# Sum of squares for the last output norm moved to accumulating DMAs, with the vector and GpSimd order around the output pairs rearranged

A Trainium2 kernel in raw Bass, reviewed for correctness before it was run.

## The reference

~~~python
import math
import jax
import jax.numpy as jnp
from jax import lax
import numpy as np
D_MODEL = 2048
BATCH = 1
SEQ = 512
DEPTH = 2
CHUNK = 64
N_MEM = 256
N_EVEN = (DEPTH + 1) // 2
N_ODD = DEPTH // 2
EPS = 1e-6
A_HEADS = 8
A_HEAD_DIM = 128
A_WIDTH = A_HEADS * A_HEAD_DIM
A_CONV = 4
B_HEADS = 8
B_QK_DIM = 64
B_QK_WIDTH = B_HEADS * 2 * B_QK_DIM
B_V_DIM = 2 * B_QK_DIM
B_WIDTH = B_HEADS * B_V_DIM
Q_BLOCK = 128
ROPE_THETA = 10000.0
C_WIDTH = D_MODEL
C_CONV = 3
M_HEADS = 4
M_HEAD_DIM = 128
M_WIDTH = M_HEADS * M_HEAD_DIM
AB_SIZES = (3 * A_WIDTH, A_WIDTH, A_HEADS, A_HEADS, B_QK_WIDTH, B_QK_WIDTH, B_WIDTH, B_WIDTH)
AB_IN = 4 * A_WIDTH + 2 * A_HEADS + 2 * B_QK_WIDTH + 2 * B_WIDTH
AB_OUT = A_WIDTH + B_WIDTH
kernel_name = 'hybrid_gdn_diffattn_shortconv_trunk'
def rms_norm(x, gain):
    xf = x.astype(jnp.float32)
    y = xf * lax.rsqrt(jnp.mean(xf * xf, axis=-1, keepdims=True) + EPS)
    return (y * gain.astype(jnp.float32)).astype(x.dtype)
def l2_normalize(x):
    xf = x.astype(jnp.float32)
    return (xf * lax.rsqrt(jnp.sum(xf * xf, axis=-1, keepdims=True) + EPS)).astype(x.dtype)
def split_sizes(t, sizes):
    return jnp.split(t, np.cumsum(sizes)[:-1].tolist(), axis=-1)
def causal_depthwise_conv(u, w):
    k = w.shape[0]
    return lax.conv_general_dilated(u, w[:, None, :].astype(u.dtype), window_strides=(1,),
                                    padding=[(k - 1, 0)], dimension_numbers=('NWC', 'WIO', 'NWC'),
                                    feature_group_count=u.shape[-1])
def rope_tables(seq, dim):
    inv_freq = ROPE_THETA ** (-jnp.arange(0, dim, 2, dtype=jnp.float32) / dim)
    ang = jnp.arange(seq, dtype=jnp.float32)[:, None] * inv_freq[None, :]
    return jnp.cos(ang), jnp.sin(ang)
def apply_rope(t, cos, sin):
    tf = t.astype(jnp.float32)
    t1, t2 = jnp.split(tf, 2, axis=-1)
    c = cos[None, :, None, None, :]
    s = sin[None, :, None, None, :]
    return jnp.concatenate([t1 * c - t2 * s, t2 * c + t1 * s], axis=-1).astype(t.dtype)
def lambda_init(layer):
    return 0.8 - 0.6 * math.exp(-0.3 * layer)
def gated_delta_rule(q, k, v, g, beta):
    bsz, seq, heads, dk = q.shape
    dv = v.shape[-1]
    n = seq // CHUNK
    f32 = jnp.float32
    def chunks(t):
        t = t.astype(f32).reshape((bsz, n, CHUNK, heads) + t.shape[3:])
        return jnp.moveaxis(t, 3, 1)
    q = chunks(q) * (dk ** -0.5)
    k = chunks(k)
    v = chunks(v)
    g = chunks(g)
    beta = chunks(beta)
    decay = jnp.cumsum(g, axis=-1)
    tril = jnp.tril(jnp.ones((CHUNK, CHUNK), dtype=bool))
    strict = jnp.tril(jnp.ones((CHUNK, CHUNK), dtype=bool), -1)
    diff = decay[..., :, None] - decay[..., None, :]
    gamma = jnp.where(tril, jnp.exp(jnp.where(tril, diff, 0.0)), 0.0)
    k_beta = k * beta[..., None]
    n_mat = jnp.where(strict, jnp.einsum('bhnid,bhnjd->bhnij', k_beta, k) * gamma, 0.0)
    eye = jnp.eye(CHUNK, dtype=f32)
    rhs = jnp.concatenate([v * beta[..., None], k_beta * jnp.exp(decay)[..., None]], axis=-1)
    sol = lax.linalg.triangular_solve(eye + n_mat, rhs, left_side=True, lower=True, unit_diagonal=True)
    u, w = sol[..., :dv], sol[..., dv:]
    qk = jnp.where(tril, jnp.einsum('bhnid,bhnjd->bhnij', q, k) * gamma, 0.0)
    q_dec = q * jnp.exp(decay)[..., None]
    k_dec = k * jnp.exp(decay[..., -1:] - decay)[..., None]
    chunk_decay = jnp.exp(decay[..., -1])
    def step(state, xs):
        qk_i, qd_i, kd_i, u_i, w_i, cd_i = xs
        v_new = u_i - jnp.einsum('bhcd,bhde->bhce', w_i, state)
        o = jnp.einsum('bhcd,bhde->bhce', qd_i, state) + jnp.einsum('bhij,bhje->bhie', qk_i, v_new)
        state = state * cd_i[..., None, None] + jnp.einsum('bhcd,bhce->bhde', kd_i, v_new)
        return state, o
    xs = tuple(jnp.moveaxis(t, 2, 0) for t in (qk, q_dec, k_dec, u, w, chunk_decay))
    state0 = jnp.zeros((bsz, heads, dk, dv), f32)
    _, o = lax.scan(step, state0, xs)
    return jnp.transpose(o, (1, 0, 3, 2, 4)).reshape(bsz, seq, heads, dv)
def differential_attention(q, k, v, lam):
    bsz, seq = q.shape[:2]
    nqb = seq // Q_BLOCK
    scale = B_QK_DIM ** -0.5
    qb = jnp.transpose(q.reshape(bsz, nqb, Q_BLOCK, B_HEADS, 2, B_QK_DIM), (1, 0, 3, 4, 2, 5))
    kt = jnp.transpose(k, (0, 2, 3, 1, 4))
    vt = jnp.transpose(v, (0, 2, 1, 3)).astype(jnp.float32)
    key_chunk = jnp.arange(seq) // CHUNK
    def one_block(args):
        blk, q_blk = args
        s = jnp.einsum('bhmqd,bhmkd->bhmqk', q_blk, kt, preferred_element_type=jnp.float32) * scale
        q_chunk = (blk * Q_BLOCK + jnp.arange(Q_BLOCK)) // CHUNK
        allowed = key_chunk[None, :] <= q_chunk[:, None]
        p = jax.nn.softmax(jnp.where(allowed, s, -jnp.inf), axis=-1)
        a = p[:, :, 0] - lam * p[:, :, 1]
        return jnp.einsum('bhqk,bhkd->bhqd', a, vt)
    o = lax.map(one_block, (jnp.arange(nqb), qb))
    return jnp.transpose(o, (1, 0, 3, 2, 4)).reshape(bsz, seq, B_HEADS, B_V_DIM)
def ab_mixer(h, w_in, conv_w, a_log, dt_bias, a_norm, lam_params, b_norm, w_out, lam_init, cos, sin):
    bsz, seq, _ = h.shape
    qkv_a, z_a, b_a, g_a, q_b, k_b, v_b, z_b = split_sizes(h @ w_in, AB_SIZES)
    qkv_a = jax.nn.silu(causal_depthwise_conv(qkv_a, conv_w))
    q_a, k_a, v_a = jnp.split(qkv_a, 3, axis=-1)
    a_heads = lambda t: t.reshape(bsz, seq, A_HEADS, A_HEAD_DIM)
    q_a = l2_normalize(a_heads(q_a))
    k_a = l2_normalize(a_heads(k_a))
    beta = jax.nn.sigmoid(b_a.astype(jnp.float32))
    log_decay = -jnp.exp(a_log.astype(jnp.float32)) * jax.nn.softplus(g_a.astype(jnp.float32) + dt_bias.astype(jnp.float32))
    o_a = gated_delta_rule(q_a, k_a, a_heads(v_a), log_decay, beta).astype(h.dtype)
    y_a = rms_norm(o_a, a_norm) * jax.nn.silu(a_heads(z_a))
    q_b = apply_rope(q_b.reshape(bsz, seq, B_HEADS, 2, B_QK_DIM), cos, sin)
    k_b = apply_rope(k_b.reshape(bsz, seq, B_HEADS, 2, B_QK_DIM), cos, sin)
    lp = lam_params.astype(jnp.float32)
    lam = jnp.exp(jnp.sum(lp[0] * lp[1])) - jnp.exp(jnp.sum(lp[2] * lp[3])) + lam_init
    o_b = differential_attention(q_b, k_b, v_b.reshape(bsz, seq, B_HEADS, B_V_DIM), lam).astype(h.dtype)
    y_b = rms_norm(o_b, b_norm) * (1.0 - lam_init) * jax.nn.silu(z_b.reshape(bsz, seq, B_HEADS, B_V_DIM))
    y = jnp.concatenate([y_a.reshape(bsz, seq, A_WIDTH), y_b.reshape(bsz, seq, B_WIDTH)], axis=-1)
    return y @ w_out
def conv_mixer(h, w_in, conv_w, w_out):
    u, b_gate, c_gate, z = jnp.split(h @ w_in, 4, axis=-1)
    y = b_gate * causal_depthwise_conv(c_gate * u, conv_w)
    return (y * jax.nn.silu(z)) @ w_out
def memory_cross_attention(h, mem_h, w_q, w_kv, w_o):
    bsz, seq, _ = h.shape
    n_mem = mem_h.shape[1]
    q, z = jnp.split(h @ w_q, 2, axis=-1)
    k, v = jnp.split(mem_h @ w_kv, 2, axis=-1)
    q = q.reshape(bsz, seq, M_HEADS, M_HEAD_DIM)
    k = k.reshape(bsz, n_mem, M_HEADS, M_HEAD_DIM)
    v = v.reshape(bsz, n_mem, M_HEADS, M_HEAD_DIM)
    s = jnp.einsum('bshd,bmhd->bhsm', q, k, preferred_element_type=jnp.float32) * (M_HEAD_DIM ** -0.5)
    p = jax.nn.softmax(s, axis=-1)
    o = jnp.einsum('bhsm,bmhd->bshd', p.astype(v.dtype), v).reshape(bsz, seq, M_WIDTH)
    return (o * jax.nn.silu(z)) @ w_o
def setup_inputs(seed: int = 0) -> dict:
    key = jax.random.key(seed)
    ks = jax.random.split(key, 22)
    f32 = jnp.float32
    def normal(k, shape, scale):
        return jax.random.normal(k, shape, f32) * scale
    def gain(k, shape):
        return 1.0 + normal(k, shape, 0.05)
    dt = jnp.exp(jax.random.uniform(ks[10], (N_EVEN, A_HEADS), f32, math.log(1e-3), math.log(1e-1)))
    return {
        'x': normal(ks[0], (BATCH, SEQ, D_MODEL), 1.0),
        'mem': normal(ks[1], (BATCH, N_MEM, D_MODEL), 1.0),
        'norm_pre': gain(ks[2], (DEPTH, D_MODEL)),
        'norm_post': gain(ks[3], (DEPTH, D_MODEL)),
        'xattn_norm_pre': gain(ks[4], (DEPTH, D_MODEL)),
        'xattn_norm_post': gain(ks[5], (DEPTH, D_MODEL)),
        'mem_norm': gain(ks[6], (DEPTH, D_MODEL)),
        'ab_w_in': normal(ks[7], (N_EVEN, D_MODEL, AB_IN), D_MODEL ** -0.5),
        'a_conv': normal(ks[8], (N_EVEN, A_CONV, 3 * A_WIDTH), A_CONV ** -0.5),
        'a_A_log': jnp.log(jax.random.uniform(ks[9], (N_EVEN, A_HEADS), f32, 1.0, 16.0)),
        'a_dt_bias': jnp.log(jnp.expm1(dt)),
        'a_out_norm': gain(ks[11], (N_EVEN, A_HEAD_DIM)),
        'b_lambda': normal(ks[12], (N_EVEN, 4, B_QK_DIM), 0.1),
        'b_out_norm': gain(ks[13], (N_EVEN, B_V_DIM)),
        'ab_w_out': normal(ks[14], (N_EVEN, AB_OUT, D_MODEL), AB_OUT ** -0.5),
        'c_w_in': normal(ks[15], (N_ODD, D_MODEL, 4 * C_WIDTH), D_MODEL ** -0.5),
        'c_conv': normal(ks[16], (N_ODD, C_CONV, C_WIDTH), C_CONV ** -0.5),
        'c_w_out': normal(ks[17], (N_ODD, C_WIDTH, D_MODEL), C_WIDTH ** -0.5),
        'm_w_q': normal(ks[18], (DEPTH, D_MODEL, 2 * M_WIDTH), D_MODEL ** -0.5),
        'm_w_kv': normal(ks[19], (DEPTH, D_MODEL, 2 * M_WIDTH), D_MODEL ** -0.5),
        'm_w_o': normal(ks[20], (DEPTH, M_WIDTH, D_MODEL), M_WIDTH ** -0.5),
    }
def reference(x, mem, norm_pre, norm_post, xattn_norm_pre, xattn_norm_post, mem_norm,
              ab_w_in, a_conv, a_A_log, a_dt_bias, a_out_norm, b_lambda, b_out_norm, ab_w_out,
              c_w_in, c_conv, c_w_out, m_w_q, m_w_kv, m_w_o):
    cos, sin = rope_tables(x.shape[1], B_QK_DIM)
    for layer in range(DEPTH):
        h = rms_norm(x, norm_pre[layer])
        if layer % 2 == 0:
            e = layer // 2
            y = ab_mixer(h, ab_w_in[e], a_conv[e], a_A_log[e], a_dt_bias[e], a_out_norm[e],
                         b_lambda[e], b_out_norm[e], ab_w_out[e], lambda_init(layer), cos, sin)
        else:
            o = layer // 2
            y = conv_mixer(h, c_w_in[o], c_conv[o], c_w_out[o])
        x = x + rms_norm(y, norm_post[layer])
        h = rms_norm(x, xattn_norm_pre[layer])
        m = rms_norm(mem, mem_norm[layer])
        y = memory_cross_attention(h, m, m_w_q[layer], m_w_kv[layer], m_w_o[layer])
        x = x + rms_norm(y, xattn_norm_post[layer])
    return x
_drawn_inputs = setup_inputs
def setup_inputs(seed=0):
    import zlib
    import numpy as np
    out = dict(_drawn_inputs(seed))
    spreads = {}
    factors = {}
    for name, (base, spread) in spreads.items():
        noise = np.random.default_rng([zlib.crc32(name.encode()), seed]).standard_normal(out[name].shape)
        drawn = base * np.exp(spread * noise) if base else spread * noise
        out[name] = jnp.asarray(drawn.astype(out[name].dtype))
    for name, factor in factors.items():
        out[name] = (out[name] * factor).astype(out[name].dtype)
    return out
~~~

## The kernel before

This version passed the check below.

Parts that the change does not touch are left out, as marked.

~~~python
import concourse.bass as bass
import concourse.mybir as mybir
import math
from contextlib import ExitStack
import numpy as np
F32, F32R = mybir.dt.float32, mybir.dt.float32r
ALU, ACT, AX = mybir.AluOpType, mybir.ActivationFunctionType, mybir.AxisListType
P = 128
T, D, MEM = 512, 2048, 256
KT = D // P
TT = T // P
EPS = 1e-6
HEADS, HD = 8, 128
QK = 64
MH = 4
CH = 64
LAM_INIT = 0.8 - 0.6 * math.exp(0.0)
AB_B = 4 * 1024 + 2 * HEADS
RAW_SLOTS, SPLIT_SLOTS = 4, 4
CW = 4 * 256
NEG = -1e30
BASE = 16
LEVELS = (16,)
AB_ITERS = 8
C_AB, P_AB = 0, 0
C_KV, P_KV = C_AB + 16 * AB_ITERS, P_AB + 4 * AB_ITERS
# ... lines 27 to 29 left out
C_C, P_C = C_O0 + 8, P_O0 + 8
# ... lines 31 to 33 left out
CHUNKS = C_O1 + 8
CONST = {}
# ... lines 36 to 40 left out
CONST_W = _at
RESIDENT_W = CONST["cos"][0]
PARAM = {}
# ... lines 44 to 49 left out
PARAM_W = _at
class Steps:
    def __init__(self, sem, book):
        self.sem, self.book, self.n, self.i = sem, book, 0, 0
    def round(self, i):
# ... lines 55 to 65 left out
D_HOPS = (["tr", "dk", "qb", "e1", "e2", "vb", "e5"] + [f"{x}{s}" for s in (4, 5) for x in ("p", "y")]
          + ["uw"] + [f"{x}{c}" for c in range(T // CH) for x in ("r", "s")] + ["ft"])
B_HOPS = ["vt"]
# ... lines 69 to 71 left out
C_HOPS = ["s0"] + [x for h in range(MH - 1) for x in (f"t{h}", f"s{h + 1}", f"o{h}")] + [f"t{MH - 1}", f"o{MH - 1}"]
# ... lines 73 to 83 left out
D_PLACES = {"tr": 2, "dk": 7, "qb": 4, "e1": 0, "e2": 4, "vb": 5, "e5": 5, "p": 1, "y4": 3, "y5": 2, "uw": 1, "r0": 2,
            "r": 1, "s0": 2, "s2": 2, "s4": 2, "s6": 2, "s": 1, "s7": 4}
B_REPLY = {"vt": 1.2, "a": 0.8, "a00": 2.0, "a10": 2.0, "b": 1.2, "b03": 1.8, "b13": 1.8, "f": 0.6}
D_SLOTS, B_SLOTS = placed(D_HOPS, 1, D_PLACES), weighted(B_HOPS, 18, 63, B_REPLY)
C_PLACES = {"s0": 5, "t": 0, "s": 2, "o": 2, "t3": 2}
C_SLOTS = placed(C_HOPS, 42, C_PLACES)
LAST_UNITS = ([(f, t) for f in (0, 1) for t in range(TT)] + [(f, t) for f in (2, 3) for t in (0, 1)]
              + [(f, t) for t in (2, 3) for f in (2, 3)])
MEM_TURNS = (2, 7, 8, 9, 10, 11, 12, 13)
TURN_Q, TURN_K = 3, 7
SPLIT_BEHIND = (9, 13)
AHEAD = 2
ACT_AHEAD, VECTOR_AHEAD = (1, 6, 7, 11, 12), (5, 8, 9, 13, 14)
# ... lines 97 to 103 left out
START_SPLITS = {(0, 0): 0, (0, 1): 1, (1, 1): 2, (1, 3): 3, (2, 1): 4, (2, 3): 5, (3, 1): 6, (3, 3): 7}
# ... lines 105 to 112 left out
S_ORDER = ("A11", "S3", "S1", "A12", "S2", "S4", "A22")
S_BANK, S_FRESH = (0, 1, 2, 0, 1, 2, 1), (0, 1, 2, 5)
S_PAIRS, OUT_PAIRS = 28, 6
S_CHUNKS = 7 * S_PAIRS
S_ALL = 7 * (S_PAIRS + OUT_PAIRS)
S_SLOTS = 3
HT = T // 2
OUT1_TILES = (8, 0, 4, 12)
OUT1_ORDER = (8, 9, 10, 11, 0, 1, 2, 3, 4, 5, 6, 7, 12, 13, 14, 15)
KEPT_Y = 8
SUMS_AT, HIGHS_AT, LOWS_AT = {9: 0, 13: 1}, {10: 0, 13: 1}, {11: 0, 14: 1}
def run_of(q):
    return (0, S_PAIRS, C_C) if q < S_PAIRS else (S_PAIRS, S_PAIRS + OUT_PAIRS, C_OUT1 - 8)
def s_slot(i):
    return (i + 2) % S_SLOTS
# ... lines 128 to 131 left out
def build(nc, books, dram):
    ctx = ExitStack()
    with ctx:
        sb = lambda name, width, dt=F32: ctx.enter_context(nc.sbuf_tensor(name, [P, width], dt))
        sem = lambda name: ctx.enter_context(nc.semaphore(name))
        steps = lambda name: Steps(sem(name), books.setdefault(name, {}))
        X = sb("residual", KT * T)
        X_at = nc.sbuf_base - 4 * KT * T
# ... lines 140 to 160 left out
        acc = [ctx.enter_context(nc.psum_tensor(f"acc{n}", [P, T], F32)) for n in range(4)]
        m01 = ctx.enter_context(nc.psum_tensor("m01", [P, 2, T], F32))
        m23 = ctx.enter_context(nc.psum_tensor("m23", [P, 2, T], F32))
        M = [m01[:, 0, :], m01[:, 1, :], m23[:, 0, :], m23[:, 1, :]]
# ... lines 165 to 215 left out
        mem_in_sb = work[:, kv_at:kv_at + KT * MEM]
        Y, acc_sq, cq, cz = wk(KT * T, 0), wk(T), wk(MH * T), wk(MH * T)
        assert wk.end <= kv_at
        sqt, rs_sq = cq[:, 0:2 * T], acc_sq
        cp, cpt = Y[:, 0:2 * T], Y[:, 2 * T:4 * T]
        zt = lambda h: Y[:, (4 + h) * T:(5 + h) * T]
# ... lines 222 to 232 left out
        s_raw = {"r0": (raw[:, 0:CW], raw[:, CW:2 * CW]), "r2": (raw[:, 2 * CW:3 * CW], raw[:, 3 * CW:4 * CW]),
                 "r1": (mv[:, 0:CW], raw_a12[:, :]), "r3": (mk[:, 0:CW], mk[:, 0:CW])}
        s_s3 = lambda q: raw[:, CW:2 * CW] if q in (0, S_PAIRS) else raw_s3[:, :]
        home = {"A11": "r0", "S2": "r0", "S1": "r2", "A12": "r1", "S4": "r1", "A22": "r3"}
        s_source = lambda q, name: s_s3(q) if name == "S3" else s_raw[home[name]][q % 2]
# ... lines 238 to 241 left out
        fourths_out = lambda b: Y[:, 4 * T:6 * T].rearrange("p (k n) -> p k n", n=HT) if b else four(Y, 8, 0)
        sq_out = lambda k: (Y[:, (14 + k % 2) * T:(15 + k % 2) * T] if k < 12 else cq[:, (k % 2) * T:(k % 2 + 1) * T])
        out_corner = lambda n, f, h: Y[:, (2 * n + f) * T + h * HT:(2 * n + f) * T + (h + 1) * HT]
        corner = lambda q, f, h: corner_of(q % 4, f, h) if q < S_PAIRS else out_corner(q - S_PAIRS + 2, f, h)
        before_first, before_second, before_third = (lambda b, k=k, t=t: four(t, 4 * b + k, 1) for k, t in ((0, X), (8, X), (0, Y)))
        def moving(q, pos, kt):
            if pos in (1, 2, 4):
                third = turned_y if q < S_PAIRS else turned_o
                tile_, k = ((third, kt), (turned_x, kt), (turned_x, kt + 8))[(1, 2, 4).index(pos)]
                both = tile_[:, k * T:(k + 1) * T].rearrange("p (a n) -> p a n", a=2)
# ... lines 252 to 268 left out
        xt = lambda k: X[:, bass.ds(k * T, T)]
        yt = lambda k: Y[:, bass.ds(k * T, T)]
        mem_k = lambda k: mem_in_sb[:, k * MEM:(k + 1) * MEM]
        mem_h = lambda H, l, k: H[:, l * KT * MEM + k * MEM:l * KT * MEM + (k + 1) * MEM]
        mkt = lambda l, h: mk[:, (l * MH + h) * MEM:(l * MH + h + 1) * MEM]
        params_in, consts_in, tables_in, gate_in, reloaded, out_done = (
            sem(n) for n in ("params_in", "consts_in", "tables_in", "gate_in", "reloaded", "out_done"))
        gain_in = sem("gain_in")
        x_in, mem_in = [sem(f"x_in{k}") for k in range(KT)], [sem(f"mem_in{g}") for g in range(4)]
        raw_in = [sem(f"raw_in{n}") for n in range(RAW_SLOTS)]
        hi_ready, lo_ready, chunk_used = sem("hi_ready"), sem("lo_ready"), sem("chunk_used")
        acc_free = sem("acc_free")
        blocks_out, blocks_in, inverse_out, inverse_in = (sem(n) for n in ("blocks_out", "blocks_in", "inverse_out", "inverse_in"))
        const_set = sem("const_set")
        decay_out, decay_in = sem("decay_out"), sem("decay_in")
        s_in = {(r, n): sem(f"wino_{r}_{n}_in") for r in ("r0", "r1", "r2") for n in range(2)}
        a22_in, s3_in = sem("wino_a22_in"), sem("wino_s3_in")
        s_sum = {name: sem(f"wino_{name}_summed") for name in ("S1", "S2", "S3", "S4")}
        s_hi, s_lo, s_used = (sem(f"wino_{n}") for n in ("hi", "lo", "used"))
        s_p1, s_p7, s_c11, s_ev = (sem(f"wino_{n}") for n in ("p1", "p7", "c11", "evacuated"))
        turn_scaled, turn_in, turn_hi, turn_lo = (sem(f"turned_{n}") for n in ("scaled", "sums", "hi", "lo"))
        x_kept, y_kept, x_back, x_back2 = (sem(n) for n in ("x_kept", "y_kept", "x_back", "x_back2"))
        y_back = [sem(f"y_back{k}") for k in range(KEPT_Y)]
        SM, SA, SV, SG = steps("start_mm"), steps("start_act"), steps("start_vec"), steps("start_pool")
        EA, EV = steps("evac_act"), steps("evac_vec")
        GM, GA, GV, GG = steps("delta_mm"), steps("delta_act"), steps("delta_vec"), steps("delta_pool")
        BM, BA, BV, BG = steps("attn_mm"), steps("attn_act"), steps("attn_vec"), steps("attn_pool")
        MM, MA, MV, MG = steps("mem_mm"), steps("mem_act"), steps("mem_vec"), steps("mem_pool")
        OA, OG = steps("outproj_act"), steps("outproj_pool")
        ZA, ZV = steps("split_act"), steps("split_vec")
        NM, NA, NV, NG = steps("norm_mm"), steps("norm_act"), steps("norm_vec"), steps("norm_pool")
        CM, CA, CV = steps("cross_mm"), steps("cross_act"), steps("cross_vec")
        VA, VV = steps("conv_act"), steps("conv_vec")
        TA, TV = steps("z_act"), steps("z_vec")
        WA, WV = steps("wino_act"), steps("wino_vec")
        YA, YV = steps("last_in_act"), steps("last_in_vec")
        FM, FA, FV, FG = steps("final_mm"), steps("final_act"), steps("final_vec"), steps("final_pool")
        block = ctx.enter_context(nc.Block())
        LAYERS_Q, LAYERS_O, P_Q, P_O = (C_Q0, C_Q1), (C_O0, C_O1), (P_Q0, P_Q1), (P_O0, P_O1)
        @block.sync
        def _(sp):
            sp.dma_start(par[:, :], dram["parameters"]).then_inc(params_in, 16)
            def load(w, block, g, n=0):
# ... lines 312 to 320 left out
            def ab_loads(like, n=0):
                block = 4 * ((16 + like - 4 if like >= 4 else like) + n)
                for j, sec in enumerate((3072, 0, 1024, 2048)):
                    if like == 0 and j < 2:
                        continue
                    if like == 5 and j == 3:
                        sp.wait_ge(*GA("end", 3))
# ... lines 328 to 395 left out
            for c in range(16):
                j, kt0 = opening_chunk(c)
                load(dram["c_w_in"], 32 * conv_sections[j] + kt0 // 4, C_C + c)
                if c in (9, 11):
                    for k in range(8 * (c // 11), 8 * (c // 11) + 8):
                        sp.wait_ge(*(NG(f"x{k}", 1) if k > 1 else NV(f"x{k}", 1)))
                        sp.dma_start(dram["x_kept"][k], xt(k)).then_inc(x_kept, 16)
            def s_load(q, at, home_, sem_):
                if q < S_PAIRS:
                    w, block = dram["c_w_in"], 4 * (8 * conv_sections[q % 4] + q // 4 + 1) + at
                else:
                    w, block = dram["c_w_out"], 4 * (q - S_PAIRS + 2) + at
                sp.dma_start(home_, w[P * block:P * (block + 1), :]).then_inc(sem_, 16)
            def s_loads(q):
# ... lines 410 to 442 left out
            def after_pairs(end, c):
                q = end - 2 + c % 2
                sp.wait_ge(s_lo, 7 * q + (5 if c < 2 else 3))
                sp.wait_ge(s_sum["S4" if c < 2 else "S2"], q + 1)
            for q in range(S_PAIRS):
                s_loads(q)
                n = q // 4
                if q % 4 == 2 and n < 4:
                    sp.wait_ge(*WV("y", n))
                    sp.dma_start(dram["y_kept"][2 * n:2 * n + 2].rearrange("k p n -> p k n"),
                                 y_at(n).rearrange("p (k n) -> p k n", k=2)).then_inc(y_kept, 16)
            for n in range(2):
                for c in (0, 2, 1, 3) if n == 0 else range(4):
                    if n == 0:
                        after_pairs(S_PAIRS, c)
                    load(dram["c_w_out"], 4 * n + OUT1_TILES[c] // 4, C_OUT1 + 4 * n + c)
                    if (n, c) == (0, 2):
                        sp.wait_ge(s_used, 7 * (S_PAIRS - 1) + 2)
                        sp.wait_ge(y_kept, 16 * 4)
                        for k in range(KEPT_Y):
                            sp.dma_start(y_tile(k), dram["y_kept"][k]).then_inc(y_back[k], 16)
            for q in range(S_PAIRS, S_PAIRS + OUT_PAIRS):
                s_loads(q)
            for c in (0, 2, 1, 3):
                j, kt0 = opening_chunk(c)
                after_pairs(S_PAIRS + OUT_PAIRS, c)
                load(dram["m_w_q"], 16 + 4 * j + kt0 // 4, C_Q1 + c)
                if c == 2:
                    sp.wait_ge(x_kept, 16 * KT)
                    sp.wait_ge(s_used, S_ALL - 7 + 3)
                    for k in range(8):
                        sp.dma_start(xt(k), dram["x_kept"][k]).then_inc(x_back, 16)
            sp.wait_ge(s_used, S_ALL - 7 + 5)
            for k in range(8, KT):
                sp.dma_start(xt(k), dram["x_kept"][k]).then_inc(x_back2, 16)
            sp.wait_ge(s_lo, S_ALL)
            sp.wait_ge(*CM("o3", 0))
            for n, home in enumerate((mk, mv)):
# ... lines 481 to 489 left out
        def _(act):
# ... lines 491 to 755 left out
            def out_square(r, n, pair):
                for j in range(2):
                    final = (n, j) == (7, 1)
                    act.wait_ge(*((chunk_used, done_at(pair)) if final else (acc_free, 2 * pair + j + 1)))
                    if n:
                        act.wait_ge(*OG(f"a{2 * n + j - 2}", r))
                    act.activation(sqt[:, j * T:(j + 1) * T], bank(pair, j) if final else yt(2 * n + j), ACT.Square)\
                        .then_inc(*OA.did(f"s{2 * n + j}"))
# ... lines 764 to 773 left out
            def norm(r):
# ... lines 775 to 777 left out
                for k in range(KT):
# ... lines 779 to 782 left out
                    act.activation(yt(k), xt(k), ACT.Square).then_inc(*NA.did(f"sq{k}"))
                    split_ahead(split, ACT_AHEAD, k, (C_Q0, C_C, C_Q1)[r])
            def cross(l):
                CA.round(l)
# ... lines 787 to 855 left out
            def scaled(kt):
                act.wait_ge(x_kept, 16 * KT)
                act.wait_ge(*NV("lo15", 1))
                for k in (kt, kt + 8):
# ... lines 860 to 881 left out
            conv_first()
            def product_copy(i, ready):
                q, pos = divmod(i, 7)
                if pos == 1:
# ... lines 886 to 899 left out
            def wino_group(n):
                r = n - 1
                WA.round(r)
                for s in range(28):
# ... lines 904 to 908 left out
                    else:
                        ready = [WV("cu" if j == 0 else "conv", r - 1) if r else (acc_free, 2 * (P_C + 4))]
                    product_copy(i, ready)
                    if i and i + 2 < S_CHUNKS:
                        s_split(i + 2)
                    if n == 1 and s in (1, 2):
# ... lines 915 to 923 left out
                    if n == 7 and s >= 26:
                        act.wait_ge(s_used, S_CHUNKS - 2 + s - 26)
                        split(C_OUT1 + s - 26)
            for n in range(1, 8):
                wino_group(n)
            def last_input(first, end):
                for k in OUT1_ORDER[first:end]:
                    if k >= KEPT_Y:
                        act.wait_ge(s_used, S_CHUNKS - 1)
                        act.wait_ge(*WV("y", k // 2))
                    else:
                        act.wait_ge(s_used, S_CHUNKS)
                        act.wait_ge(y_back[k], 16)
                    act.activation(H_hi[:, k * T:(k + 1) * T], y_tile(k), ACT.Copy).then_inc(*YA.did(f"hi{k}"))
# ... lines 938 to 942 left out
            last_input(8, 12)
            split(C_OUT1 + 3)
            last_input(12, 16)
            def turned_high_out(b, n):
                if n == 0:
                    act.wait_ge(turn_in, 8 + 4 * b + 2)
                    to, of = four(turned_x, 4 * b, 0), before_first(b)
                elif n == 1:
                    act.wait_ge(turn_in, 8 + 4 * b + 3)
                    to, of = four(turned_x, 4 * b + 8, 0), before_second(b)
                elif n == 2:
                    act.wait_ge(turn_in, 8 + 4 * b + 1)
                    to, of = four(turned_o, 4 * b, 0), four(third_out, 4 * b, 1)
                else:
                    act.wait_ge(turn_in, 16)
                    act.wait_ge(chunk_used, C_OUT1 + 8)
                    to, of = four(H_hi, 4 * b, 1), fourths_out(b)
                act.activation(to, of, ACT.Copy, scale=-1.0 if n == 1 else 1.0).then_inc(turn_hi, 1)
            def out_squares(k, ready):
                act.wait_ge(*ready)
                if k > 1:
                    act.wait_ge(*OG(f"a{k - 2}", 2))
                act.activation(sq_out(k), yt(k), ACT.Square).then_inc(*OA.did(f"s{k}"))
            def wino_out():
                OA.round(2)
                split(C_OUT1 + 4)
                for n in (2, 0, 1):
                    turned_high_out(0, n)
                split(C_OUT1 + 5)
                split(C_OUT1 + 6)
                for n in (2, 0, 1):
                    turned_high_out(1, n)
                act.wait_ge(turn_in, 16)
                for k in (0, 1):
                    out_squares(k, (acc_free, 2 * P_OUT1 + k + 1))
                split(C_OUT1 + 7)
                for i in range(S_CHUNKS, S_CHUNKS + S_SLOTS):
                    s_split(i)
                for i in range(S_CHUNKS, S_ALL):
                    q, pos = divmod(i, 7)
                    n = q - S_PAIRS + 2
                    product_copy(i, [(turn_lo, 16)] + ([OG("a11", 2)] if n == 7 else []))
                    if i > S_CHUNKS and i + 2 < S_ALL:
                        s_split(i + 2)
                    if n == 2 and pos in (1, 2):
                        turned_high_out(pos - 1, 3)
                    if pos in (2, 3):
                        k = 2 * n - 4 + pos
                        if n == 7 and pos == 2:
                            act.wait_ge(s_used, S_ALL - 7 + 2)
                        out_squares(k, (acc_free, 2 * (P_OUT1 + 2)) if n == 2 else (s_ev, evacs(q - 1, "C21")))
                    if i >= S_ALL - 2:
                        act.wait_ge(s_used, i)
                        split(C_Q1 + i - S_ALL + 2)
                q = S_PAIRS + OUT_PAIRS - 1
                out_squares(14, (s_ev, evacs(q, "C12")))
                out_squares(15, (s_ev, evacs(q, "C21")))
                act.wait_ge(s_used, S_ALL)
                split(C_Q1 + 2)
            wino_out()
            norm(2)
            cross(1)
            def last_projection():
                for u, (f, t) in enumerate(LAST_UNITS):
# ... lines 1007 to 1010 left out
                    if u > 1:
                        pf, pt = LAST_UNITS[u - 2]
                        act.wait_ge(*FA(f"s{pf}{pt}"))
                    act.activation(sqt[:, (u % 2) * T:(u % 2 + 1) * T], acc[u % 4][:, :], ACT.Square,
                                   accum_out=square_sums[:, 4 * t + f:4 * t + f + 1]).then_inc(*FA.did(f"s{f}{t}"))
                    for k in (2 * u, 2 * u + 1) if u < 8 else ():
# ... lines 1017 to 1023 left out
        def _(pe):
# ... lines 1025 to 1083 left out
            def delta(name, i):
# ... lines 1085 to 1117 left out
                elif name[0] == "p":
# ... lines 1119 to 1125 left out
                    for h, t, a in hta if name == "p4" else quarters:
                        if name == "p4":
                            last = pe.matmul(corner(m01, h, t, a), c_t[ra(a), oa(h, t, a)], inv[ra(a), oa(h, t, a)],
                                             start=True, stop=True)
                            continue
                        up, lo = slice(CH * a, CH * a + 32), slice(CH * a + 32, CH * a + CH)
                        w = slice(0, CH) if (h, t, a) == (0, 0, 0) else lo
# ... lines 1133 to 1135 left out
                elif name[0] == "y":
# ... lines 1137 to 1141 left out
                    for h, t, a in hta if name == "y4" else quarters:
                        if name == "y4":
                            last = pe.matmul(corner(m01, h, t, a), prod[ra(a), oa(h, t, a)], inv_t[ra(a), oa(h, t, a)],
                                             start=True, stop=True)
                            continue
                        up, lo = slice(CH * a, CH * a + 32), slice(CH * a + 32, CH * a + CH)
                        w = slice(0, CH) if (h, t, a) == (0, 0, 0) else up
# ... lines 1149 to 1298 left out
            def last_chunk(g, pair, kt0, last_kt, r):
# ... lines 1300 to 1303 left out
                for j in range(2):
# ... lines 1305 to 1315 left out
                    if j == int(last_kt < KT - 1):
                        pe.wait_ge(*OG("a13", r))
                        ss_part(acc_sq, True, False)
            def two_chunks(g, pair, ready):
# ... lines 1320 to 1346 left out
            def norm(r):
                pe.wait_ge(*OA("s14", r))
                ss_part(sqt[:, 0:T], False, False)
                pe.wait_ge(*OA("s15", r))
                ss_part(sqt[:, T:2 * T], False, True).then_inc(*NM.did("ss"))
                pe.wait_ge(*NG("pow", r))
                rows(lambda t: M[1][:, t * P:(t + 1) * P], lambda t: powed[:, t:t + 1], TT).then_inc(*NM.did("rows"))
            def opening(r, c0, p0):
                high = lambda kt: NA(f"hi{kt}", r) if kt > 1 else NV(f"hi{kt}", r)
                pe.wait_ge(acc_free, 2 * p0)
                for q in range(4):
                    pe.wait_ge(lo_ready, c0 + 2 * q + 2)
                    for k in range(4):
# ... lines 1360 to 1363 left out
                        if kt == KT - 1:
                            pe.wait_ge(*NV(f"lo{kt}", r))
                            for n, j in ((0, 0), (0, 1), (1, 0), (1, 1)):
# ... lines 1367 to 1370 left out
                                if j == 1:
                                    last.then_inc(chunk_used, 1)
                            continue
                        for n, j in ((0, 0), (0, 1), (1, 0), (1, 1)):
                            o = at_(n, j)
# ... lines 1376 to 1384 left out
            def next_rms(r, c, k):
                if (c, k) == (9, 3):
                    pe.wait_ge(*NV("sum", r))
                    for t in range(TT):
                        last = pe.matmul(M[0][:, t:t + 1], acc_sq[:, t * P:(t + 1) * P], ones, start=True, stop=True)
                    last.then_inc(*NM.did("ss2"))
                if (c, k) == (10, 1):
# ... lines 1392 to 1478 left out
            def wino_product(q, pos):
# ... lines 1480 to 1494 left out
                for kt in range(8):
                    turned = 8 * (q // S_PAIRS)
                    if q == first and pos in (1, 2, 4):
                        pe.wait_ge(turn_lo, turned + 3 * (kt // 4) + (1, 2, 4).index(pos) + 1)
                    elif q == first and pos == 6:
                        pe.wait_ge(turn_lo, turned + 6 + kt // 4 + 1)
                    o = s * CW + kt * P
                    pe.matmul(out.rearrange("p (a n) -> p a n", a=2), w_hi[:, o:o + P], moving(q, pos, kt)[0],
                              start=kt == 0 and pos in S_FRESH, stop=False, skip_group_check=True)
                pe.wait_ge(s_lo, i + 1)
                for kt in range(8):
                    o = s * CW + kt * P
                    last = pe.matmul(high_half(out), w_lo[:, o:o + P], moving(q, pos, kt)[1], start=False, stop=kt == 7,
                                     skip_group_check=True)
                last.then_inc(s_used, 1)
            for q in range(S_PAIRS):
                for pos in range(7):
                    wino_product(q, pos)
            NM.round(2)
            for n in range(2):
                for c in range(4):
                    chunk(C_OUT1 + 4 * n + c, P_OUT1 + n, OUT1_TILES[c], KT - 1,
                          ready=(lambda kt: YV(f"lo{kt}")) if n == 0 else None, first_kt=OUT1_TILES[0])
            for q in range(S_PAIRS, S_PAIRS + OUT_PAIRS):
                for pos in range(7):
                    wino_product(q, pos)
            pe.wait_ge(*OG("a13", 2))
            ss_part(acc_sq, True, False).then_inc(*NM.did("last0"))
            norm(2)
            cross(1, 2)
            last_projection()
        @block.vector
        def _(dve):
            TTO, STT, TS = dve.tensor_tensor, dve.scalar_tensor_tensor, dve.tensor_scalar
            is_split = set()
            def split(g, n=0):
                if isinstance(n, int):
                    g, n = g + 16 * n, 0
                    if g >= CHUNKS or g in is_split:
                        return
                    is_split.add(g)
                c, s = g % RAW_SLOTS, g % SPLIT_SLOTS
                dve.wait_ge(hi_ready, 16 * n + g + 1)
                TTO(w_lo[:, s * CW:(s + 1) * CW], raw[:, c * CW:(c + 1) * CW],
                    w_hi[:, s * CW:(s + 1) * CW].bitcast(F32), ALU.subtract).then_inc(lo_ready, 1)
            dve.wait_ge(params_in, 16)
            def start_low(k):
                dve.wait_ge(*SA(f"hi{k}"))
# ... lines 1543 to 1945 left out
            def norm(r):
# ... lines 1947 to 1975 left out
                if r == 2:
                    dve.wait_ge(x_back, 16 * 8)
                whole(0)
                scaled(1)
# ... lines 1980 to 2174 left out
            def turned_low(b):
                for n in (2, 0, 1):
# ... lines 2177 to 2179 left out
                    STT(out=four(home_, k, 1), in0=of, scalar=-1.0 if n == 1 else 1.0,
                        in1=four(home_, k, 0).bitcast(F32), op0=ALU.mult, op1=ALU.subtract).then_inc(turn_lo, 1)
            def fourth_low(b):
                dve.wait_ge(turn_hi, 6 + b + 1)
                TTO(four(H_lo, 4 * b, 1), fourths(b), four(H_hi, 4 * b, 1).bitcast(F32), ALU.subtract).then_inc(turn_lo, 1)
            def conv_first():
                for c in range(16):
# ... lines 2187 to 2285 left out
            def wino_group(n):
                r = n - 1
                WV.round(r)
                for s in range(28):
                    i = 28 * r + s
                    if i:
                        evacuate_product((i - 1) // 7, (i - 1) % 7)
                    if i and i + 2 < S_CHUNKS:
                        s_split(i + 2)
                    q, pos = divmod(i, 7)
# ... lines 2296 to 2310 left out
            last_input(0, 4)
            evacuate_product(S_PAIRS - 1, 6)
            WV.round(7)
            finish(7, 1)
# ... lines 2315 to 2322 left out
            def turned_sums_out(b):
                (low0, low1), (high0, high1) = ([four(Y, 4 * b + k, h) for h in range(2)] for k in (0, 8))
                dve.wait_ge(s_used, S_CHUNKS)
                for k in range(4 * b, 4 * b + 4):
                    dve.wait_ge(y_back[k], 16)
# ... lines 2328 to 2333 left out
            def turned_low_out(b):
                for n in (2, 0, 1):
# ... lines 2336 to 2339 left out
                        dve.wait_ge(turn_in, 8 + 4 * b + 4)
                    STT(out=four(home_, k, 1), in0=of, scalar=-1.0 if n == 1 else 1.0,
                        in1=four(home_, k, 0).bitcast(F32), op0=ALU.mult, op1=ALU.subtract).then_inc(turn_lo, 1)
            def fourth_low_out(b):
                dve.wait_ge(turn_hi, 14 + b + 1)
                TTO(four(H_lo, 4 * b, 1), fourths_out(b), four(H_hi, 4 * b, 1).bitcast(F32), ALU.subtract).then_inc(turn_lo, 1)
            def take_out(n):
                dve.wait_ge(chunk_used, done_at(P_OUT1 + n))
                for j in range(2):
                    dve.tensor_copy(yt(2 * n + j), bank(P_OUT1 + n, j)).then_inc(acc_free, 1)
            def wino_out():
                turned_sums_out(0)
                split(C_OUT1 + 5)
                take_out(0)
                turned_sums_out(1)
                split(C_OUT1 + 6)
                turned_low_out(0)
                split(C_OUT1 + 7)
                turned_low_out(1)
                for i in range(S_CHUNKS, S_CHUNKS + S_SLOTS):
                    s_split(i)
                take_out(1)
                for i in range(S_CHUNKS, S_ALL):
                    if i > S_CHUNKS:
                        evacuate_product((i - 1) // 7, (i - 1) % 7)
                        if i + 2 < S_ALL:
                            s_split(i + 2)
                    q, pos = divmod(i, 7)
                    if pos in (0, 2):
                        weight_sum(q, ("S2", "S4")[pos // 2])
                    if q == S_PAIRS and pos in (1, 2):
                        fourth_low_out(pos - 1)
                    if i >= S_ALL - 2:
                        split(C_Q1 + i - S_ALL + 2)
                evacuate_product(S_PAIRS + OUT_PAIRS - 1, 6)
                split(C_Q1 + 2)
            wino_out()
            norm(2)
            cross(1, 2)
            last_projection()
        @block.gpsimd
        def _(pool):
            def power(src, dst, n):
                return pool.tensor_tensor(dst[:, 0:n], src[:, 0:n], minus_half[:, 0:n], ALU.pow)
            pool.memset(minus_half, -0.5).then_inc(const_set, 1)
            pool.memset(half, 0.5).then_inc(const_set, 1)
            pool.wait_ge(const_set, 2)
            for k in range(1, KT):
                pool.wait_ge(*SA(f"sq{k}"))
                if k > 1:
                    pool.wait_ge(*SG.last())
                pool.tensor_tensor(sq_sum, sq_sum if k > 1 else sq_in[:, 0:T], sq_in[:, k * T:(k + 1) * T], ALU.add)\
                    .then_inc(*SG.did("sum"))
            pool.wait_ge(*SV("stat"))
            power(stat, powed, 4).then_inc(*SG.did("pow"))
            def delta(i):
                GG.round(i)
# ... lines 2397 to 2422 left out
            for i in range(4):
                attention_pair(i)
            def wino_sums(q):
                w, block = ((dram["c_w_in"], 4 * (8 * (0, 2, 1, 3)[q % 4] + q // 4 + 1)) if q < S_PAIRS else
                            (dram["c_w_out"], 4 * (q - S_PAIRS + 2)))
                quarter = lambda at_: w[P * (block + at_):P * (block + at_ + 1), :]
                if q:
                    pool.wait_ge(s_sum["S3"], 16 * q)
                    pool.wait_ge(s_sum["S1"], 16 * q)
                pool.wait_ge(s3_in, 16 * (q + 1))
                pool.dma_start(s_s3(q), quarter(0), accum_op=ALU.add).then_inc(s_sum["S3"], 16)
                pool.wait_ge(s_in["r2", q % 2], 16 * (q // 2 + 1))
                pool.dma_start(s_raw["r2"][q % 2], quarter(3), accum_op=ALU.add).then_inc(s_sum["S1"], 16)
            for r in range(3):
                OG.round(r)
                NG.round(r)
                if r == 0:
                    pool.wait_ge(reloaded, 16 * KT)
                elif r == 2:
                    pool.wait_ge(*WV("cb", 6))
                else:
                    pool.wait_ge(*NM("ss2", r - 1))
                pool.memset(acc_sq, 0.0).then_inc(*OG.did())
                for k in range(KT - 2):
                    if r == 2 and k >= 2 and k % 2 == 0 and k // 2 <= OUT_PAIRS:
                        wino_sums(S_PAIRS + k // 2 - 1)
                    pool.wait_ge(*OA(f"s{k}", r))
                    pool.wait_ge(*OG.last())
                    pool.tensor_tensor(acc_sq, acc_sq, sq_out(k) if r == 2 else sqt[:, (k % 2) * T:(k % 2 + 1) * T], ALU.add)\
                        .then_inc(*OG.did(f"a{k}"))
                pool.wait_ge(*NV("stat", r))
                power(stat, powed, 4).then_inc(*NG.did("pow"))
                for k in range(KT):
                    if k < 2:
                        continue
                    pool.wait_ge(*NV(f"y{k}", r))
                    if r == 2 and k in (2, 8):
                        pool.wait_ge(*((x_back, 16 * 8) if k == 2 else (x_back2, 16 * 8)))
                    pool.tensor_tensor(xt(k), xt(k), yt(k), ALU.add).then_inc(*NG.did(f"x{k}"))
                pool.wait_ge(*NV("stat2", r))
                power(stat, powed, 4).then_inc(*NG.did("pow2"))
                if r == 1:
                    for q in range(S_PAIRS):
                        wino_sums(q)
            for t in range(TT):
                pool.wait_ge(*FV(f"stat{t}"))
                pool.tensor_tensor(powed[:, t:t + 1], stat[:, t:t + 1], minus_half[:, 0:1], ALU.pow).then_inc(*FG.did(f"pow{t}"))
            pool.wait_ge(*FA("y33"))
            y4 = token_y(3, 3).rearrange("p (k n) -> p k n", n=P)
            pool.tensor_tensor(y4, y4, token_x(3, 3), ALU.add).then_inc(*FG.did("z33"))
def done_at(pair):
    for p0, c0, n, per in ((P_O1, C_O1, 8, 1), (P_Q1, C_Q1, 4, 4), (P_OUT1, C_OUT1, 2, 4), (P_C, C_C, 32, 4),
                           (P_O0, C_O0, 8, 1), (P_OUT0, C_OUT0, 12, 4), (P_KV + 5, C_KV + 24, 1, 8), (P_KV + 3, C_KV + 16, 2, 4),
                           (P_KV + 2, C_KV + 8, 1, 8), (P_AB, C_AB, 34, 4)):
        if not isinstance(pair, int) or pair >= p0:
            return c0 + per * (pair - p0 + 1)
def shape_constants():
# ... lines 2480 to 2496 left out
    put("cos", np.tile(np.cos(angle), (4, 1)))
    put("sin", np.concatenate([-np.sin(angle), np.sin(angle)] * 2, axis=0))
    return c
def kernel(x, mem, norm_pre, norm_post, xattn_norm_pre, xattn_norm_post, mem_norm, ab_w_in, a_conv, a_A_log,
# ... lines 2501 to 2527 left out
    for final in (False, True):
        nc = bacc.Bacc("TRN2", target_bir_lowering=False, num_devices=1, dynamic_dma_scratch_size=1024)
        dram = {n: nc.dram_tensor("in_" + n, a.shape, F32, kind="ExternalInput").ap() for n, a in arrays.items()}
        dram["out"] = nc.dram_tensor("out", (T, D), F32, kind="ExternalOutput").ap()
        dram["blocks"] = nc.dram_tensor("diagonal_blocks", (64, BASE * BASE), F32, kind="Internal").ap()
        dram["decays"] = nc.dram_tensor("decay_rows", (4 * HEADS, P), F32, kind="Internal").ap()
        dram["x_kept"] = nc.dram_tensor("residual_kept", (KT, P, T), F32, kind="Internal").ap()
        dram["y_kept"] = nc.dram_tensor("conv_kept", (KEPT_Y, P, T), F32, kind="Internal").ap()
        dram["inverses"] = nc.dram_tensor("block_inverses", (BASE, 64 * BASE), F32, kind="Internal").ap()
# ... lines 2537 to 2540 left out
~~~

## The change

In round 2, the running sum of squares for the post-norm no longer uses GpSimd `tensor_tensor` adds. Each square tile is added into `acc_sq` by a GpSimd-issued accumulating DMA, counted on a new semaphore `sq_added`. Weight sums for the output pairs are issued one pair earlier. On the vector engine, `take_out(1)` moves behind the first `weight_sum`, and the first `C_Q1` low splits move to the end, so that pair evacuations are not held up.

~~~diff
--- before.py
+++ after.py
@@ -286,9 +286,9 @@
         s_sum = {name: sem(f"wino_{name}_summed") for name in ("S1", "S2", "S3", "S4")}
         s_hi, s_lo, s_used = (sem(f"wino_{n}") for n in ("hi", "lo", "used"))
         s_p1, s_p7, s_c11, s_ev = (sem(f"wino_{n}") for n in ("p1", "p7", "c11", "evacuated"))
         turn_scaled, turn_in, turn_hi, turn_lo = (sem(f"turned_{n}") for n in ("scaled", "sums", "hi", "lo"))
-        x_kept, y_kept, x_back, x_back2 = (sem(n) for n in ("x_kept", "y_kept", "x_back", "x_back2"))
+        x_kept, y_kept, x_back, x_back2, sq_added = (sem(n) for n in ("x_kept", "y_kept", "x_back", "x_back2", "squares_added"))
         y_back = [sem(f"y_back{k}") for k in range(KEPT_Y)]
         SM, SA, SV, SG = steps("start_mm"), steps("start_act"), steps("start_vec"), steps("start_pool")
         EA, EV = steps("evac_act"), steps("evac_vec")
         GM, GA, GV, GG = steps("delta_mm"), steps("delta_act"), steps("delta_vec"), steps("delta_pool")
@@ -960,9 +960,9 @@
                 act.activation(to, of, ACT.Copy, scale=-1.0 if n == 1 else 1.0).then_inc(turn_hi, 1)
             def out_squares(k, ready):
                 act.wait_ge(*ready)
                 if k > 1:
-                    act.wait_ge(*OG(f"a{k - 2}", 2))
+                    act.wait_ge(sq_added, 16 * (k - 1))
                 act.activation(sq_out(k), yt(k), ACT.Square).then_inc(*OA.did(f"s{k}"))
             def wino_out():
                 OA.round(2)
                 split(C_OUT1 + 4)
@@ -980,9 +980,9 @@
                     s_split(i)
                 for i in range(S_CHUNKS, S_ALL):
                     q, pos = divmod(i, 7)
                     n = q - S_PAIRS + 2
-                    product_copy(i, [(turn_lo, 16)] + ([OG("a11", 2)] if n == 7 else []))
+                    product_copy(i, [(turn_lo, 16)] + ([(sq_added, 16 * 12)] if n == 7 else []))
                     if i > S_CHUNKS and i + 2 < S_ALL:
                         s_split(i + 2)
                     if n == 2 and pos in (1, 2):
                         turned_high_out(pos - 1, 3)
@@ -1517,9 +1517,9 @@
                           ready=(lambda kt: YV(f"lo{kt}")) if n == 0 else None, first_kt=OUT1_TILES[0])
             for q in range(S_PAIRS, S_PAIRS + OUT_PAIRS):
                 for pos in range(7):
                     wino_product(q, pos)
-            pe.wait_ge(*OG("a13", 2))
+            pe.wait_ge(sq_added, 16 * 14)
             ss_part(acc_sq, True, False).then_inc(*NM.did("last0"))
             norm(2)
             cross(1, 2)
             last_projection()
@@ -2357,22 +2357,23 @@
                 split(C_OUT1 + 7)
                 turned_low_out(1)
                 for i in range(S_CHUNKS, S_CHUNKS + S_SLOTS):
                     s_split(i)
-                take_out(1)
                 for i in range(S_CHUNKS, S_ALL):
                     if i > S_CHUNKS:
                         evacuate_product((i - 1) // 7, (i - 1) % 7)
                         if i + 2 < S_ALL:
                             s_split(i + 2)
                     q, pos = divmod(i, 7)
                     if pos in (0, 2):
                         weight_sum(q, ("S2", "S4")[pos // 2])
+                    if i == S_CHUNKS:
+                        take_out(1)
                     if q == S_PAIRS and pos in (1, 2):
                         fourth_low_out(pos - 1)
-                    if i >= S_ALL - 2:
-                        split(C_Q1 + i - S_ALL + 2)
+                split(C_Q1)
                 evacuate_product(S_PAIRS + OUT_PAIRS - 1, 6)
+                split(C_Q1 + 1)
                 split(C_Q1 + 2)
             wino_out()
             norm(2)
             cross(1, 2)
@@ -2443,13 +2444,22 @@
                 else:
                     pool.wait_ge(*NM("ss2", r - 1))
                 pool.memset(acc_sq, 0.0).then_inc(*OG.did())
                 for k in range(KT - 2):
-                    if r == 2 and k >= 2 and k % 2 == 0 and k // 2 <= OUT_PAIRS:
-                        wino_sums(S_PAIRS + k // 2 - 1)
+                    if r == 2 and k == 2:
+                        wino_sums(S_PAIRS)
+                    if r == 2 and k >= 2 and k % 2 == 0 and k // 2 < OUT_PAIRS:
+                        wino_sums(S_PAIRS + k // 2)
                     pool.wait_ge(*OA(f"s{k}", r))
+                    if r == 2:
+                        if k == 0:
+                            pool.wait_ge(*OG.last())
+                        else:
+                            pool.wait_ge(sq_added, 16 * k)
+                        pool.dma_start(acc_sq, sq_out(k), accum_op=ALU.add).then_inc(sq_added, 16)
+                        continue
                     pool.wait_ge(*OG.last())
-                    pool.tensor_tensor(acc_sq, acc_sq, sq_out(k) if r == 2 else sqt[:, (k % 2) * T:(k % 2 + 1) * T], ALU.add)\
+                    pool.tensor_tensor(acc_sq, acc_sq, sqt[:, (k % 2) * T:(k % 2 + 1) * T], ALU.add)\
                         .then_inc(*OG.did(f"a{k}"))
                 pool.wait_ge(*NV("stat", r))
                 power(stat, powed, 4).then_inc(*NG.did("pow"))
                 for k in range(KT):
~~~

## The check

The check is the build for the chip, then a run in the instruction-level simulator with its race detector on. The run must end, and the outputs must be finite and agree with the reference within bounds. The ways it can end:

A. it passes
B. a data race: two accesses to the same memory (SBUF, PSUM or DRAM) that nothing orders, a PSUM bank conflict among them
C. a semaphore race: a wait that different increments can meet, or an increment or clear that is not ordered with a wait and can change what the wait sees
D. deadlock or hang: instructions wait on each other for ever, whether the build finds the cycle, the simulator stops, or the run times out
E. NaN or inf turns up in an output or on the way
F. wrong values: finite, but they differ from the reference by more than the check allows
G. a read of memory that was never written or still holds another tile's data, or an access out of bounds
H. the build refuses the kernel: no space, an operand or instruction that the hardware rules do not allow, or a check of the builder such as low-precision accumulation
I. the chip stops the program with an error

## The review, before the run

**Count translation on `sq_added`.** Fourteen DMAs (k = 0..13) each add 16.
- The old `a{k-2}` means DMAs 0..k-2 are done, which is k-1 of them: `act.wait_ge(sq_added, 16 * (k - 1))`.
- `a11` becomes 16*12 and `a13` becomes 16*14. The final value is 224, so every wait is reachable.

**Mixed increments.** DMA k is issued only after `pool.wait_ge(sq_added, 16 * k)`. One DMA is in flight on this semaphore at a time, so no threshold can be met by a mixture of completions. This also serialises the read-modify-write of `acc_sq`, as the Trainium skill page "DMA: Bandwidth & Descriptors" requires for accumulating DMAs.

**`acc_sq`.**
- The memset precedes DMA 0 through `pool.wait_ge(*OG.last())` at k == 0.
- PE reads after 224.
- Later vector-engine use follows PE through the `ss`, `stat`, `pow`, `rows` chain.

**`sq_out(k)`.**
- ACT writes it. The DMA reads it after `OA(f"s{k}", r)`.
- The next writer, k+2, waits for 16*(k+1), which means DMA k has finished.
- Tiles 14 and 12 use the same `cq` half. Square 14 waits for 16*13, so DMA 12 is done.
- PE reads squares 14 and 15 directly.

**Y tiles 14 and 15.** They hold squares for k < 12 and become the corners of pair n = 7. ACT waits for 16*12 in `product_copy`. The vector engine also writes these corners, in `evacuate_product`, whose body is not shown. It must learn of DMAs 10 and 11 through ACT (`s_hi` or the copy semaphores).

The old `wino_sums(S_PAIRS + 5)` was issued at k = 12, after `a11`. That gave the vector engine a second chain through `s_sum["S1"]`, though only up to `a10`, the last add that Pool had waited for. It is now issued at k = 10, so that chain does not cover DMAs 10 and 11.

ACT's `ready` wait cannot fall at pos 1 or 2. For n = 2 it includes `turn_lo` 16, which needs `turned_high_out(1, 3)` after pos 2. So it guards a later copy, most likely C11 at pos 4. Vector evacuations after that are ordered by the copy's semaphore or by `s_split` waiting on ACT. A vector corner write before that point would be exposed. This is the least trusted place.

**Deadlock through earlier `wino_sums`.**
- Relative pair m (m ≥ 2) is now summed before square 2m. It needs only square 2m-1, which ACT makes in pair m-2 at pos 3.
- ACT needs S3 of pair m in iteration 7m-1, later than that.
- Square 2m+2, in pair m at pos 2, waits for DMA 2m, which sits behind `wino_sums(m)`. That needs loads freed by splits of pair m-1, which ACT and the vector engine have already passed.
- m = 1 needs only squares 0 and 1.
- All six pairs are still summed once: m = 0 and 1 at k = 2, then m = 2..5 at k = 4, 6, 8, 10.

**`take_out(1)` behind `weight_sum`.** The S1 sum that `weight_sum` needs was already required by `s_split(S_CHUNKS + 2)`, so no new dependency arises. ACT squares 2 and 3 still wait for `acc_free` 2*(P_OUT1+2), and the count is unchanged.

**Late `C_Q1` low splits.** The `lo_ready` order is unchanged. ACT makes the high parts of `C_Q1` and `C_Q1 + 1` before it waits for C12 and C21. So vector `split(C_Q1)` ahead of the last evacuation closes no cycle. `w_lo` slots stay guarded by ACT's `s_used` waits feeding `hi_ready`.

**Build.**
- It is a GpSimd-issued fp32 add, and `wino_sums` already uses `accum_op=ALU.add`. SBUF as the source is new here, but rows are 2 KiB against 4 KiB there, so descriptor demand is no larger per DMA.
- One more semaphore stays within the 256 on the core, of which some are reserved.
- Every visible `OG("a…", 2)` lookup is replaced. A hidden one would break the lookup.

**Numerics.** Same fp32 addends in the same order, onto zeros.

A 73%, B 13%, C 2%, D 4%, E 1%, F 2%, G 1%, H 4%, I 0%

Forecast: A.

## The result

The version passed the check. It also gave the right result on a Trainium2 chip.

## Which parts matter

Each of these was run through the same check:

- the change without its part at lines 964 to 964 (from `act.wait_ge(*OG(f"a{k - 2}", 2))`) of the kernel before: deadlocked ("DeadlockException: Deadlock detected! / simulate(): machine quiescent with 7 timeline(s) still parked — deadlock: /   core 0 I-1152: parked on SemWait { wait: SyncWait { sync_type: semaphore, id: 155, ant_name: Some("wino_lo"), wait_mode: sem_ge_imm, wait_value: Some(203), wait_reg: None }, receive_overhead_ns: 0 }")
- the change without its part at lines 2370 to 2451 (from `if q == S_PAIRS and pos in (1, 2):`) of the kernel before: deadlocked ("DeadlockException: Deadlock detected! / simulate(): machine quiescent with 6 timeline(s) still parked — deadlock: /   core 0 I-1152: parked on SemWait { wait: SyncWait { sync_type: semaphore, id: 155, ant_name: Some("wino_lo"), wait_mode: sem_ge_imm, wait_value: Some(203), wait_reg: None }, receive_overhead_ns: 0 }")

## Why

**Squares and the accumulator.** Square k reuses the half written for square k-2, for k = 2 to 11 and for 14 and 15; squares 12 and 13 move to `cq`. The new wait `act.wait_ge(sq_added, 16 * (k - 1))` requires k-1 completions, which are DMAs 0 to k-2. A slip to `16 * (k - 2)` would let ACT overwrite a tile that DMA k-2 may still be reading (not run).

The count is exact because Pool issues DMA k only after `pool.wait_ge(sq_added, 16 * k)`, so only one DMA counted on `sq_added` is in flight; the accumulating DMAs of `wino_sums` have other semaphores and other destinations. The Trainium skill page on DMA bandwidth and descriptors says that two DMAs sharing a semaphore can meet a threshold early. It also says that an accumulate loses a write landing between its read and its write. Without the Pool wait both hazards would be open (not run). DMA 0 follows the memset through `pool.wait_ge(*OG.last())`, and PE reads `acc_sq` only after all 14 additions, at `16 * 14`.

**Waits that had to move with the signal.** In round 2 the `continue` skips `.then_inc(*OG.did(f"a{k}"))`. The first run with a part left out restores `OG(f"a{k - 2}", 2)` in `out_squares`, and it deadlocks.
- In code order, ACT's waiter is `out_squares(2, …)`, reached at i = 198 (pair 28, position 2). The holder is Pool's trip k = 0, which no longer records `a0`.
- ACT waits there for Pool. By then it has called `s_split` only up to index 200, so `wino_lo` cannot pass 201.
- The tool reports a wait on `wino_lo` for 203. PE's `pe.wait_ge(s_lo, i + 1)` gives 203 at i = 202, but under that bound PE cannot pass its wait for 202 at i = 201. No other printed wait on `s_lo` gives 203, so the parked one most likely stands in a left-out line.

Rounds 0 and 1 still raise the old steps, so their `OG` waits stay valid.

**The second run with a part left out.** It undoes lines 2370 to 2451. By those numbers, `take_out(1)` is still gone from its old place and never inserted in the new one. Pool is also back on `tensor_tensor`, so nothing raises `sq_added`. ACT's `out_squares(2, …)` first waits for `acc_free` at `2 * (P_OUT1 + 2)`, whose last two increments come from `take_out(1)`, and then for `sq_added` at 16. Neither is met. The message shows the same parked wait for 203. With two causes present, this run does not show that either alone hangs.

**Earlier weight sums.** `wino_sums` runs for pairs 28 and 29 at k = 2, then for 30 to 33 at k = 4, 6, 8 and 10: six pairs, once each. For relative pair m from 2 up, Pool first needs square 2m-1, which ACT makes in pair m-2. ACT does not wait for the DMA behind that sum until square 2m+2, in pair m. By then ACT has issued its splits of pair m-1, so on ACT's side the order closes no cycle. The waits of the loads themselves are in left-out lines; the full version ran to its end.

**Corners of the last pair.** Y tiles 14 and 15 hold squares up to k = 11 and become corners at n = 7. `product_copy` gets `(sq_added, 16 * 12)` there, which covers DMAs 10 and 11. The sum for pair 33 now sits before DMA 10, so it cannot order those DMAs against vector writes. The race detector reported nothing in the full version. The exact chain to the vector engine lies in left-out lines.

**Not settled.** No run isolates the `take_out(1)` move, the earlier `wino_sums`, the late `C_Q1` splits, or the changed waits in `product_copy` and on PE. What number a lookup of an unrecorded step gives is not shown, as the body of `Steps` is left out.

## On a chip

A simulator pass alone would leave open whether real accumulating DMAs on one SBUF tile keep every addend; the Trainium skill page on DMA bandwidth and descriptors reports lost writes when such accesses overlap, and the wait between DMAs is what rules that out. The stated chip run gave the right result. Nothing shown says whether the version is faster.

## The review in hindsight

The forecast was right. The deciding steps were the translation of each `a{k}` wait into a count, "one DMA is in flight on this semaphore at a time", and the trace showing that the earlier `wino_sums` close no cycle. The review also found that the sum for pair 33 now covers neither DMA 10 nor DMA 11, and it gave that place the least trust with an honest reason.

One real flaw stands under Build: "A hidden one would break the lookup." It assumed that a wait on a step nobody records is refused when the kernel is built. The run that restores the old wait in `out_squares` got past the build and deadlocked in the simulator. A leftover wait therefore belonged to the chance for D, not only to H. The body of `Steps` is left out, so the review could not have read this off. It could have left open which of the two would follow.

The claim that ACT's guard most likely sits at the copy of C11 stays an inference. The pass does not confirm that position.

## What to carry to other kernels

When a producer moves to a new semaphore, list every wait on the old signal and convert each into a number of completions. One wait left behind here was enough to deadlock, and it was found in simulation, not at build. For chained accumulating DMAs on one tile, check that each waits for the full count of the one before. When a call is moved, check that its removal and its insertion stand together: the run that kept the removal without the insertion also hung, though it had a second cause as well.
